# A change to a kernel

A Trainium2 kernel in raw Bass. Each change is traced through the code before it is run; then its result is given, and at the end why.

## The inputs

From the reference program:

~~~python
D_MODEL = 2048
BATCH = 1
SEQ = 512
DEPTH = 1
HEAD_DIM = 64
ATTN_HEADS = 16
ATTN_KV_HEADS = 4
ATTN_GROUP = ATTN_HEADS // ATTN_KV_HEADS
ATTN_WIDTH = ATTN_HEADS * HEAD_DIM
KV_WIDTH = ATTN_KV_HEADS * HEAD_DIM
WINDOW = 128
BLOCK = 128
RWKV_HEADS = 16
RWKV_HEAD_SIZE = 64
RWKV_WIDTH = RWKV_HEADS * RWKV_HEAD_SIZE
DECAY_RANK = 64
ICLR_RANK = 64
VRES_RANK = 32
GATE_RANK = 160
SHIFT_WIDTH = 3 * RWKV_WIDTH + DECAY_RANK + ICLR_RANK + GATE_RANK
FFN_HIDDEN = -(-8 * D_MODEL // (3 * 256)) * 256
IN_SPLITS = (ATTN_WIDTH, KV_WIDTH, KV_WIDTH, SHIFT_WIDTH, D_MODEL, D_MODEL)
N_IN = sum(IN_SPLITS)
NORM_EPS = 1e-5
LNX_EPS = 64e-5
kernel_name = 'hybrid_swa_sink_alibi_rwkv7_gated_swiglu'
_drawn_inputs = setup_inputs
def setup_inputs(seed: int = 0) -> dict:
    key = jax.random.key(seed)
    ks = jax.random.split(key, 32)
    L, D, C = DEPTH, D_MODEL, RWKV_WIDTH
    def nrm(k, shape, scale):
        return jax.random.normal(k, shape, jnp.float32) * scale
    def uni(k, shape, lo, hi):
        return jax.random.uniform(k, shape, jnp.float32, lo, hi)
    return {
        'x': nrm(ks[0], (BATCH, SEQ, D), 1.0),
        'norm_mix': 1.0 + nrm(ks[1], (L, D), 0.02),
        'norm_ffn': 1.0 + nrm(ks[2], (L, D), 0.02),
        'norm_final': 1.0 + nrm(ks[3], (D,), 0.02),
        'w_in': nrm(ks[4], (L, D, N_IN), D ** -0.5),
        'attn_sinks': nrm(ks[5], (L, ATTN_HEADS), 0.5),
        'tshift_mix': uni(ks[6], (L, SHIFT_WIDTH), 0.0, 1.0),
        'decay_up': nrm(ks[7], (L, DECAY_RANK, C), 0.1 * DECAY_RANK ** -0.5),
        'decay_bias': uni(ks[8], (L, C), -5.0, 1.0),
        'iclr_up': nrm(ks[9], (L, ICLR_RANK, C), 0.1 * ICLR_RANK ** -0.5),
        'iclr_bias': nrm(ks[10], (L, C), 0.1),
        'gate_up': nrm(ks[11], (L, GATE_RANK, C), GATE_RANK ** -0.5),
        'k_k': 0.85 + nrm(ks[12], (L, C), 0.05),
        'k_a': 1.0 + nrm(ks[13], (L, C), 0.05),
        'r_k': nrm(ks[14], (L, RWKV_HEADS, RWKV_HEAD_SIZE), 0.1),
        'lnx_w': 1.0 + nrm(ks[15], (L, C), 0.02),
        'lnx_b': nrm(ks[16], (L, C), 0.02),
        'vres_down': nrm(ks[17], (L - 1, D, VRES_RANK), D ** -0.5),
        'vres_mix': uni(ks[18], (L - 1, VRES_RANK), 0.0, 1.0),
        'vres_up': nrm(ks[19], (L - 1, VRES_RANK, C), VRES_RANK ** -0.5),
        'vres_bias': 1.0 + nrm(ks[20], (L - 1, C), 0.1),
        'w_branch_attn': nrm(ks[21], (L, ATTN_WIDTH, D), ATTN_WIDTH ** -0.5),
        'w_branch_rwkv': nrm(ks[22], (L, C, D), C ** -0.5),
        'w_out': nrm(ks[23], (L, D, D), D ** -0.5),
        'ffn_gate': nrm(ks[24], (L, D, FFN_HIDDEN), D ** -0.5),
        'ffn_up': nrm(ks[25], (L, D, FFN_HIDDEN), D ** -0.5),
        'ffn_down': nrm(ks[26], (L, FFN_HIDDEN, D), FFN_HIDDEN ** -0.5),
    }
def setup_inputs(seed=0):
    import zlib
    import numpy as np
    out = dict(_drawn_inputs(seed))
    spreads = {}
    factors = {'norm_mix': 4.288,
     'norm_ffn': 13.488,
     'norm_final': 25.405,
     'attn_sinks': 154.244,
     'decay_up': 22.786,
     'iclr_up': 4.41,
     'iclr_bias': 4.307,
     'k_k': 45.403,
     'k_a': 3.442,
     'lnx_w': 64.0,
     'lnx_b': 64.0}
    for name, (base, spread) in spreads.items():
        noise = np.random.default_rng([zlib.crc32(name.encode()), seed]).standard_normal(out[name].shape)
        drawn = base * np.exp(spread * noise) if base else spread * noise
        out[name] = __import__('jax').numpy.asarray(drawn.astype(out[name].dtype))
    for name, factor in factors.items():
        out[name] = (out[name] * factor).astype(out[name].dtype)
    return out
~~~

## The kernel

This version passes the check below. Parts that the changes do not touch are left out, as marked.

~~~python
import math
from contextlib import ExitStack
import numpy as np
import concourse.bass as bass
from concourse import mybir
P = 128
D_MODEL, T_SEQ = 2048, 512
KD = D_MODEL // P
HEADS, HD = 16, 64
KV_HEADS = 4
GROUP = HEADS // KV_HEADS
WIDTH = HEADS * HD
# ... lines 13 to 26 left out
FFN_HIDDEN = -(-8 * D_MODEL // (3 * 256)) * 256
GROUPS_F = 4
FG = FFN_HIDDEN // P // GROUPS_F
# ... lines 30 to 34 left out
DSLOT = FG * P
# ... lines 36 to 44 left out
OUT0 = MERGE0 + KD
DOWN0 = OUT0 + KD
CHUNK_F = 512
CHUNKS = FFN_HIDDEN // CHUNK_F
CT = CHUNK_F // P
# ... lines 50 to 58 stand in the diff
UNITS = 2 * NB
SPLIT_ROW = PAIRS + PAIRS // 2
ATT_FILL = ({"first": 8, "scores": 4, "probs0": 4, "probs1": 4, "out": 10},
            {"first": 8, "scores": 2, "probs0": 2, "probs1": 2, "out": 4})
FILL_TILE0 = (ATT_TILES, LOW0, RW0)
for _g in range(STAGES):
    assert (NB * (sum(ATT_FILL[_g].values()) - ATT_FILL[_g]["first"]) + ATT_FILL[_g]["first"]
# ... lines 66 to 73 left out
    return i * per + off, off % 2, i * (per // 2) + off // 2
def first_piece(s, q):
    return 2 * q + s + 1 if q < 2 else 5 + s
def down_index(g, m):
    return index(0, 2, DOWN0 + g * KD + m)
# ... lines 79 to 96 stand in the diff
    def __init__(self, nc, at):
        self.nc, self.at = nc, at
    def __call__(self, name, shape, dt=mybir.dt.float32):
        size = int(np.prod(shape)) * (1 if dt == mybir.dt.uint8 else 4)
        t = self.nc.alloc_sbuf_tensor_at(name, [P] + list(shape), dt, offset=self.at)
        self.at += -(-size // 32) * 32
        return t
def build_layer(nc, xT, w_slots, w_ups, w_gu, w_down, norms, pair_cst, low_mu,
# ... lines 105 to 108 left out
    MUL, ADD, SUB = ALU.mult, ALU.add, ALU.subtract
    V, A, PE = nc.vector, nc.scalar, nc.tensor
# ... lines 111 to 113 left out
    hidden_dram = nc.dram_tensor("hidden_dram", (CHUNKS, CT, P, T_SEQ), f32, kind="Internal").ap()
# ... lines 115 to 183 left out
    S, SA = rw("S", [P]), rw("SA", [P])
# ... lines 185 to 200 left out
    x2 = [late(f"x2_{i}", [T_SEQ]) for i in range(2)]
    sqacc = late("sqacc", [T_SEQ])
    def place(at, name, shape, dt=f32):
        return Arena(nc, keep.at - H_BYTES - W_BYTES + at * 1024)(name, shape, dt)
# ... lines 205 to 211 stand in the diff
    block_at = {11: 24, 12: 0, 22: 144, 21: 160}
    wblock = {b: place(block_at[b], f"wblock{b}", [CT, HK * P]) for b in block_at}
    ring_at = (40, 44, 16, 20)
    ring_hi = [place(ring_at[i], f"ring_hi{i}", [CT, P], f32r) for i in range(RING)]
    ring_lo = [place(ring_at[i] + 2, f"ring_lo{i}", [CT, P], f32r) for i in range(RING)]
    u2buf, u3buf, c22buf = (place(at, n, [2, CHUNK_F])
# ... lines 218 to 224 stand in the diff
    dn_lo = [place(at, f"dn_lo{i}", [DSLOT], f32r) for i, at in enumerate((194, 0))]
    G_raw = [place(at, f"G_raw{i}", [FG, T_SEQ]) for i, at in enumerate((48, 70))]
    G_lo = [place(at, f"G_lo{i}", [FG, T_SEQ], f32r) for i, at in enumerate((48, 70))]
    G_hi = [place(at, f"G_hi{i}", [FG, T_SEQ], f32r) for i, at in enumerate((104, 126))]
    resid = place(148, "resid", [KD, T_SEQ])
    facc, fsq = place(12, "facc", [T_SEQ]), place(14, "fsq", [T_SEQ])
    tail_sq, tail_scale = place(16, "tail_sq", [T_SEQ]), place(18, "tail_scale", [T_SEQ])
    tail_ms = [place(20 + i, f"tail_ms{i}", [2])[:] for i in range(2)]
    phase_end = Arena(nc, keep.at - H_BYTES - W_BYTES + 204 * 1024)
    assert max(rw.at, att.at, early.at, late.at, phase_end.at) <= nc.sbuf_usable_end
    with ExitStack() as ctx:
        def sem(name):
            return ctx.enter_context(nc.semaphore(name))
        dense = [ctx.enter_context(nc.psum_tensor(f"dense{i}", [P, T_SEQ], f32)) for i in range(2)]
# ... lines 239 to 252 left out
        ms_ready, rms_ready = sem("ms_ready"), sem("rms_ready")
# ... lines 254 to 297 left out
        block_loaded = {11: rows_loaded[0:2], 12: rows_loaded[2:4], 22: rows_loaded[4:6],
                        21: rows_loaded[6:8]}
        rows_before = {11: 48, 12: 48, 22: 32, 21: 32}
        sums_ready = sem("sums_ready")
        ring_hi_ready, ring_lo_ready, item_done = (
            sem("ring_hi_ready"), sem("ring_lo_ready"), sem("item_done"))
        c_ready, c_read, hid_turned = sem("c_ready"), sem("c_read"), sem("hid_turned")
        hid1_stored, hid2_stored = sem("hid1_stored"), sem("hid2_stored")
        resid_loaded = [sem(f"resid_loaded{q}") for q in range(2)]
        g_loaded, g_hi_ready, g_lo_ready = sem("g_loaded"), sem("g_hi_ready"), sem("g_lo_ready")
# ... lines 308 to 316 left out
        bank_a, bank_b, bank_c, bank_d = (R[0], R[1]), (R[4], R[5]), (dense[0], dense[1]), (R[2], R[3])
        def block_wait(engine, j, b, k):
            engine.wait_ge(block_loaded[b][2 * k // HK], rows_before[b] + 16 * (j + 1))
        def bank_of(j, product):
            if product in (6, 4):
                return bank_b
            if product in (5, 3):
                return bank_d
            return (bank_a, bank_c)[(j + (product == 7)) % 2]
# ... lines 326 to 337 left out
        def second_halves(ap, level):
            dims = "p t" if len(ap.shape) == 3 else "p"
            split = ap.rearrange(f"{dims} (g two n) -> {dims} g two n", two=2, n=2 << level)
# ... lines 341 to 355 left out
        def _(sp):
            def load(ix, src=None):
                n, s, _ = ix
                if not (isinstance(n, int) and n < 2):
                    sp.wait_ge(lo_ready, n - 1)
                if src is None:
                    sp.dma_start(raw[s][:], w_slots[n]).then_inc(raw_loaded[s], 16)
                else:
                    sp.dma_start(dn_raw[s][:], src).then_inc(raw_loaded[s], 16)
            def load_resid(q):
                tiles = slice(4 * q, 4 * q + 4)
                sp.dma_start(resid[:, tiles, :], x2_dram[tiles].rearrange("k p t -> p k t")
                             ).then_inc(resid_loaded[q > 0], 16)
            def g_rows(g):
                rows = hidden_dram[:].rearrange("j c p t -> (j c) p t")[g * FG:(g + 1) * FG]
                return rows.rearrange("k p t -> p k t")
# ... lines 372 to 417 left out
            with sp.Fori(1, KD // 2) as i:
                for u in range(2):
                    m = i * 2 + u
                    load(index(i, 2, MERGE0 + u))
# ... lines 422 to 424 left out
            for s in range(2):
                load(index(0, 2, OUT0 + s))
            sp.wait_ge(m_lo_ready, KD)
            for m in range(2):
                sp.dma_start(xin[m][:], xT[m]).then_inc(xin_loaded[m], 16)
            with sp.Fori(1, KD // 2) as i:
                for u in range(2):
                    m = i * 2 + u
# ... lines 433 to 446 stand in the diff
            sp.wait_ge(tile_done, DOWN0 - 1)
            load_block(0, 11)
            sp.wait_ge(tile_done, DOWN0)
            load_block(0, 12)
# ... lines 451 to 472 stand in the diff
                else:
# ... lines 474 to 482 stand in the diff
                    load(down_index(0, 2), w_down[2])
# ... lines 484 to 493 stand in the diff
                    if m == (4 if g == 0 else 2) and g + 1 < GROUPS_F:
                        if g == 0:
                            sp.wait_ge(item_done, CHUNKS * ITEMS)
                        else:
                            sp.wait_ge(tile_done, DOWN0 + g * KD)
                        sp.wait_ge(hid1_stored, 16 * CHUNKS)
                        sp.wait_ge(hid2_stored, 16 * CHUNKS)
                        sp.dma_start(G_raw[(g + 1) % 2][:], g_rows(g + 1)).then_inc(g_loaded, 16)
# ... lines 502 to 511 left out
        def _(pool):
# ... lines 513 to 540 left out
            for h in range(2):
                pool.wait_ge(scale_copied, h + 1)
                for m in range(POOL_OUT):
                    part = resid[:, m, time_half[h]]
# ... lines 545 to 547 left out
        def _(act):
# ... lines 549 to 555 left out
            def copy(dst, src, scale=1.0):
                return A.activation(dst, src, ACT.Copy, scale=scale)
            def split(ix, full=raw, high=whi):
                n, s, h = ix
                act.wait_ge(raw_loaded[s], h * 16 + 16)
                if not (isinstance(n, int) and n < 2):
                    act.wait_ge(tile_done, n - 1)
                copy(high[s][:], full[s][:]).then_inc(hi_ready, 1)
# ... lines 564 to 646 left out
            for i in range(PAIRS // 2):
                for u in range(2):
# ... lines 649 to 737 left out
                    if p == PAIRS - 1:
                        act.wait_ge(rows_free, 1)
                        for k in range(PAIRS):
                            act.wait_ge(rows_loaded[k // 2], 48)
                            copy(H_hi[:, k, :], att_rows[k][:]).then_inc(yb_hi, 1)
                    fill("y")
                    act.wait_ge(var_read, p + 2)
                    A.activation(tmp2[:], tmp2[:], ACT.Sqrt).then_inc(var_root, 1)
            for k in range(SPLIT_ROW, KD - 1):
                act.wait_ge(rows_loaded[k // 2], 32)
                copy(H_hi[:, k, :], ystage[:, k, :]).then_inc(yb_hi, 1)
            act.wait_ge(y_fin, PAIRS)
            copy(H_hi[:, KD - 1, :], bonus[:]).then_inc(yb_hi, 1)
            with act.Fori(0, KD // 2) as i:
                for u in range(2):
# ... lines 753 to 755 left out
                    copy(tile_of(M_hi, m), mrg[u][:]).then_inc(m_hi_ready, 1)
            def ring_high(j, product, k):
                w = item_of(j, product, k)
                if product == 1:
                    block_wait(act, j, 11, k)
                elif product == 3:
                    block_wait(act, j, 22, k)
                elif product == 2:
                    block_wait(act, j, 21, k)
                else:
                    act.wait_ge(sums_ready, sum_of(j, product, k))
                if w >= RING:
                    act.wait_ge(item_done, w - RING + 1)
                elif w >= 2:
                    act.wait_ge(tile_done, DOWN0)
                copy(ring_hi[w % RING][:], wsrc[product][:, :, k * P:(k + 1) * P]).then_inc(ring_hi_ready, 1)
            def h_halves(m):
                act.wait_ge(x2_ready, m + 1)
                k, bottom = m % HK, m // HK
# ... lines 775 to 778 left out
            def store_and_square(m):
                act.dma_start(x2_dram[m], x2[m % 2][:]).then_inc(x2_stored[m % 2], 16)
                act.wait_ge(acc_ready, m + 1)
                A.activation(R[2][:], x2[m % 2][:], ACT.Square).then_inc(x2sq_ready, 1)
            def s_early(k):
                for product in EARLY:
                    act.wait_ge(s_sums_ready, k + 1)
                    copy(S_hi[product][:, k, :], S_raw[product][:, k, :]).then_inc(s_hi_ready, 1)
            for m in range(KD - 1):
                if m + 2 < KD:
                    split(index(0, 2, OUT0 + m + 2))
# ... lines 790 to 793 left out
            ring_high(0, 1, 0)
            ring_high(0, 1, 1)
            h_halves(KD - 1)
            ring_high(0, 1, 2)
            ring_high(0, 1, 3)
            s_early(HK - 1)
            store_and_square(KD - 1)
            def s_late(product):
                act.wait_ge(tile_done, DOWN0)
# ... lines 803 to 815 stand in the diff
            for j in range(CHUNKS):
                last = j == CHUNKS - 1
                for k in range(HK):
# ... lines 819 to 871 stand in the diff
                A.activation(fsq[:], resid[:, m, :], ACT.Square).then_inc(fsq_ready, 1)
            for g in range(GROUPS_F):
                for m in range(KD):
                    if g * KD + m + 1 < GROUPS_F * KD:
# ... lines 876 to 882 stand in the diff
                    if g == GROUPS_F - 1 and 1 <= m < KD - 1:
                        last_square(m - 1)
            last_square(KD - 2)
            for m in range(POOL_OUT):
                done = copy(resid[:, m, :], resid[:, m, :], norm_g[:, 2, m:m + 1])
            done.then_inc(weighted, 1)
            for h in range(2):
                act.wait_ge(tail_fin, h + 1)
                A.activation(tail_sq[:, time_half[h]], resid[:, KD - 1, time_half[h]], ACT.Square
                             ).then_inc(tail_squared, 1)
                act.wait_ge(tail_mean, h + 1)
                A.activation(tail_ms[h], tail_ms[h], ACT.Sqrt).then_inc(tail_root, 1)
                act.wait_ge(tail_spread, h + 1)
                copy(tail_scale[:, time_half[h]], R[1][:, time_half[h]]).then_inc(scale_copied, 1)
        @block.vector
        def _(dve):
# ... lines 899 to 901 left out
            def fence():
                V.drain()
# ... lines 904 to 914 left out
            def add_square(k):
                dve.wait_ge(sq_ready, k + 1)
                fence()
                V.tensor_tensor(sqsum[:], sqsum[:], sq[k % 5][:], ADD).then_inc(sq_used, 1)
            for q in range(4):
                first_low(0, q)
                for k in range(4 * q, 4 * q + 4):
                    dve.wait_ge(h_hi_ready, k + 1)
                    V.scalar_tensor_tensor(H_lo[:, k, :], X[:, k, :], norm_g[:, 0, k:k + 1],
                                           H_hi[:, k, :].bitcast(f32), MUL, SUB).then_inc(h_lo_ready, 1)
# ... lines 925 to 931 left out
            V.tensor_tensor(wlo[0][:], raw[0][:], whi[0][:].bitcast(f32), SUB).then_inc(lo_ready, 1)
# ... lines 933 to 935 left out
            V.tensor_scalar(rstd1[:], R[0][:], 1.0 / D_MODEL, NORM_EPS, MUL, ADD).then_inc(ms_ready, 1)
            dve.wait_ge(rms_ready, 1)
# ... lines 938 to 964 left out
            for g in range(STAGES):
# ... lines 966 to 996 left out
                def normalise(d, e):
# ... lines 998 to 1005 left out
                    for h in range(GROUP):
                        p_h = probs[s][:, h, k0:2 * BLOCK]
                        last = V.tensor_scalar(p_h, p_h,
# ... lines 1009 to 1021 left out
            def block_constants():
# ... lines 1023 to 1027 left out
                for level in range(BASE_LEVELS):
                    fence()
                    part = second_halves(upper[:], level)
# ... lines 1031 to 1046 left out
            for i in range(PAIRS // 2):
                for u in range(2):
# ... lines 1049 to 1126 left out
                    for t in range(NB):
                        for e in range(2):
                            bank = g_bank(2 * t + e)
# ... lines 1130 to 1182 left out
                    for t in range(NB):
# ... lines 1184 to 1192 left out
                        if t + 1 < NB:
                            dve.wait_ge(m3_done, p * (NB - 1) + t + 1)
                            dve.wait_ge(sa_ready, p * (NB - 1) + t + 1)
                            for e in range(2):
                                d = slice(e * HD, e * HD + HD)
                                last = V.scalar_tensor_tensor(S[d, d], R[4][d, d], carry[d, t:t + 1],
# ... lines 1199 to 1250 left out
            def add_x2_square(m):
                dve.wait_ge(x2sq_ready, m + 1)
                V.tensor_tensor(sqacc[:], sqacc[:], R[2][:], ADD).then_inc(acc_ready, 1)
# ... lines 1254 to 1265 left out
            def s_early_low(k):
                for place_of, product in enumerate(EARLY):
                    dve.wait_ge(s_hi_ready, len(EARLY) * k + place_of + 1)
                    if product == 6:
                        fence()
                    V.tensor_tensor(S_lo[product][:, k, :], S_raw[product][:, k, :],
                                    S_hi[product][:, k, :].bitcast(f32), SUB).then_inc(s_lo_ready, 1)
            def ring_low(j, product, k):
                w = item_of(j, product, k)
                dve.wait_ge(ring_hi_ready, w + 1)
                V.tensor_tensor(ring_lo[w % RING][:], wsrc[product][:, :, k * P:(k + 1) * P],
                                ring_hi[w % RING][:].bitcast(f32), SUB).then_inc(ring_lo_ready, 1)
# ... lines 1278 to 1286 left out
            ring_low(0, 1, 0)
            ring_low(0, 1, 1)
            residual(KD - 1)
            ring_low(0, 1, 2)
            ring_low(0, 1, 3)
# ... lines 1292 to 1294 left out
            def of_tile(b, k):
                return wblock[b][:, :, k * P:(k + 1) * P]
            def t_one(j, k):
                block_wait(dve, j, 12, k)
                V.tensor_tensor(of_tile(11, k), of_tile(12, k), of_tile(11, k), SUB).then_inc(sums_ready, 1)
            def t_three(j, k):
                block_wait(dve, j, 22, k)
                V.tensor_tensor(of_tile(12, k), of_tile(22, k), of_tile(12, k), SUB).then_inc(sums_ready, 1)
            def t_two(j, k):
# ... lines 1304 to 1318 stand in the diff
                                       u3buf[:, a, :], MUL, MUL).then_inc(c_ready, 1)
            def g_low(g, t):
                dve.wait_ge(g_hi_ready, g * FG + t + 1)
                V.tensor_tensor(G_lo[g % 2][:, t, :], G_raw[g % 2][:, t, :],
                                G_hi[g % 2][:, t, :].bitcast(f32), SUB).then_inc(g_lo_ready, 1)
            for j in range(CHUNKS):
                last = j == CHUNKS - 1
                for k in range(HK):
# ... lines 1327 to 1368 stand in the diff
                        V.tensor_tensor(u2buf[:, k - 3, :], u2buf[:, k - 3, :], bank_b[k - 3][:], ADD
                                        ).then_inc(c_ready, 1)
                    if k in (5, 6):
                        fence()
                        if j:
                            dve.wait_ge(hid2_stored, 16 * j)
                        else:
                            for u in range(2):
# ... lines 1377 to 1417 stand in the diff
                    dve.wait_ge(resid_loaded[0], 16)
                if g == 0 and m == 4:
                    dve.wait_ge(resid_loaded[1], 48)
                dve.wait_ge(tile_done, n + 1)
                V.tensor_tensor(resid[:, m, :], resid[:, m, :], dense[s][:], ADD).then_inc(bank_read, 1)
            for g in range(GROUPS_F - 1):
                for m in range(KD):
                    down_tile(g, m)
                    first = 5 if g == 0 else 4
                    if first <= m < first + FG:
                        g_low(g + 1, m - first)
            V.memset(facc[:], 0.0)
            fence()
            for m in range(KD - 1):
# ... lines 1432 to 1434 left out
                V.tensor_tensor(facc[:], facc[:], fsq[:], ADD).then_inc(acc_ready, 1)
            def tail_down(h):
                dve.wait_ge(half_done, h + 1)
                part = resid[:, KD - 1, time_half[h]]
                V.tensor_tensor(part, part, last_bank[h][:, 0:HALF_T], ADD).then_inc(tail_fin, 1)
# ... lines 1440 to 1464 left out
        def _(pe):
# ... lines 1466 to 1502 left out
            for g in range(STAGES):
# ... lines 1504 to 1524 left out
                def turn(d, e):
# ... lines 1526 to 1528 left out
                    for half in range(0 if d else 1, 2):
                        bank = (R[5], R[0])[half]
# ... lines 1531 to 1563 left out
            for i in range(PAIRS // 2):
                for u in range(2):
# ... lines 1566 to 1645 left out
                    for at_level, level in enumerate(range(BASE_LEVELS, LEVELS)):
# ... lines 1647 to 1654 left out
                        for e in range(2):
                            for t in range(NB):
                                at = (e * NB + t) * CHUNK
                                for c in range(2):
                                    rows = heads[c]
# ... lines 1660 to 1679 left out
                    first, second = heads
# ... lines 1681 to 1756 left out
            def high_first(n, u):
                s, bank = (MERGE0 + u) % 2, halves[u][0]
# ... lines 1759 to 1800 left out
            def gate_up_items(j, product, ks):
                banks = bank_of(j, product)
                for k in ks:
                    w = item_of(j, product, k)
                    pe.wait_ge(ring_lo_ready, w + 1)
                    if j == 0 and product in EARLY:
                        pe.wait_ge(s_lo_ready, len(EARLY) * k + EARLY.index(product) + 1)
                    for a in range(2):
                        tok = slice(a * P, (a + 1) * P)
                        high, rest = ring_hi[w % RING], ring_lo[w % RING]
                        PE.matmul(banks[a][:], S_hi[product][:, k, tok], high[:],
                                  start=(k == 0 and product not in (3, 2)), stop=False, skip_group_check=True)
                        PE.matmul(banks[a][:], S_lo[product][:, k, tok], high[:],
                                  start=False, stop=False, skip_group_check=True)
                        done = PE.matmul(banks[a][:], S_hi[product][:, k, tok], rest[:],
                                         start=False, stop=(k == HK - 1), skip_group_check=True)
                    done.then_inc(item_done, 1)
            def turn_hidden(banks, buf):
                for c in range(CT):
                    for a in range(2):
                        at = c % 2 * HALF_T + a * P
                        done = PE.transpose(banks[c // 2][:, at:at + P], buf[:, a, c * P:(c + 1) * P], ident)
# ... lines 1823 to 1829 stand in the diff
                    for a in range(4):
                        done = PE.matmul(R[2][:, a:a + 1], sqacc[:, a * P:(a + 1) * P], ones[:, 0:1],
# ... lines 1832 to 1866 stand in the diff
            for g in range(GROUPS_F):
                for m in range(KD - 1 if g == GROUPS_F - 1 else KD):
# ... lines 1869 to 1876 stand in the diff
                        pe.wait_ge(g_lo_ready, g * FG + FG)
                        down_steps(g, m, [FG - 1]).then_inc(tile_done, 1)
# ... lines 1879 to 1886 stand in the diff
            def half_tile(h, k0, k1):
                bank, cols = last_bank[h][:, 0:HALF_T], time_half[h]
                for k in range(k0, k1):
                    wk = slice(k * P, (k + 1) * P)
                    PE.matmul(bank, w_last[:, wk], last_hi[:, k, cols], start=(k == 0), stop=False)
                    PE.matmul(bank, w_last[:, wk], last_lo[:, k, cols], start=False, stop=False)
                    done = PE.matmul(bank, w_last_lo[:, wk], last_hi[:, k, cols], start=False,
                                     stop=(k == FG - 1))
                if k1 == FG:
                    done.then_inc(half_done, 1)
            def tail_sums(h):
                pe.wait_ge(acc_ready, KD + 1 + KD - 1)
                pe.wait_ge(tail_squared, h + 1)
                for b in range(2):
                    tok = slice(h * HALF_T + b * P, h * HALF_T + (b + 1) * P)
# ... lines 1902 to 1913 left out
            pe.wait_ge(lo_ready, last + 1)
            pe.wait_ge(bank_read, last - OUT0 + 1)
# ... lines 1916 to 1950 left out
def kernel(**inputs):
# ... lines 1952 to 1955 left out
    at = np.cumsum([0, WIDTH, KV_WIDTH, KV_WIDTH, WIDTH, WIDTH, WIDTH, DECAY_RANK, ICLR_RANK,
                    GATE_RANK, D_MODEL, D_MODEL])
# ... lines 1958 to 1982 left out
    w_down = np.concatenate([_tiles(down[g]) for g in range(GROUPS_F)], 0)
# ... lines 1984 to 2006 left out
~~~

## The check

Each version is built for the chip and then run in the instruction-level simulator with its race detector on. The run must end, and the outputs must be finite and agree with the reference within bounds. A version can fail by a data race, a semaphore race, a deadlock, NaN or inf, wrong values, a read of memory that it has not written, or a refusal by the build. The simulator fills memory that was never written with NaN and refuses most reads of bytes that still belong to an earlier tile.

## Change 1, to the kernel above

~~~diff
--- before.py
+++ after.py
@@ -50,9 +50,9 @@
 HK = KD // 2
 HALF_T = T_SEQ // 2
 RING = 4
-PRODUCTS = (1, 7, 6, 5, 4, 3, 2)
+PRODUCTS = (1, 7, 5, 6, 2, 3, 4)
 ITEMS = HK * len(PRODUCTS)
-EARLY, LATE = (1, 7, 6), (5, 4, 3, 2)
+EARLY, LATE = (1, 7, 6), (5, 2, 3, 4)
 assert CHUNKS * CHUNK_F == FFN_HIDDEN and 2 * HK == KD
 C_MUK, C_MUR, C_MUV, C_DB, C_IB, C_KK, C_KA, C_RK, C_LW, C_LB = range(10)
 NCST = 10
@@ -79,18 +79,17 @@
 def item_of(j, product, k):
     return j * ITEMS + PRODUCTS.index(product) * HK + k
 def sum_of(j, product, k):
-    first = {5: k + 1 + max(k - 5, 0), 7: (2 * k + 7 if k < 3 else k + 9), 6: 2 * HK + k + 1,
-             4: 3 * HK + k + 1}[product]
+    first = {5: k + 1 + max(k - 6, 0), 7: (2 * k + 8 if k < 2 else k + 9), 6: 17 + k, 4: 25 + k}[product]
     return j * 4 * HK + first
-PARTS = ("u2", "u3", "c22", "c21", "hid2", "c12", "hid1")
+PARTS = ("u2", "u3", "c22", "c12", "hid1", "c21", "hid2")
 def part(j, name, a=1):
     return (j * len(PARTS) + PARTS.index(name)) * 2 + a + 1
 def copied(j, name, a=1):
     if name == "p1":
         return (10 * j - 1 if j else 1) + a
-    if name == "out1":
+    if name == "out2":
         return 10 * j + (11 if j + 1 < CHUNKS else 9) + a
-    return 10 * j + {"silu2": 3, "out2": 5, "silu1": 7}[name] + a
+    return 10 * j + {"silu1": 3, "out1": 5, "silu2": 7}[name] + a
 def after(j, product):
     return item_of(j, product, HK)
 class Arena:
@@ -205,7 +204,7 @@
     W_BYTES, H_BYTES = 6 * SLOT * 4, 2 * KD * T_SEQ * 4
     half_block = [HK, HALF_T]
     s_at = {1: 48, 7: 56, 6: 64, 5: 72, 4: 80, 3: 88, 2: 96}
-    s_hi_at = {1: 104, 7: 188, 6: 196, 5: 112, 4: 120, 3: 128, 2: 136}
+    s_hi_at = {1: 104, 7: 188, 6: 196, 5: 112, 2: 120, 3: 128, 4: 136}
     S_raw = {i: place(s_at[i], f"S_raw{i}", half_block) for i in PRODUCTS}
     S_lo = {i: place(s_at[i], f"S_lo{i}", half_block, f32r) for i in PRODUCTS}
     S_hi = {i: place(s_hi_at[i], f"S_hi{i}", half_block, f32r) for i in PRODUCTS}
@@ -218,7 +217,7 @@
                             for at, n in ((176, "u2buf"), (180, "u3buf"), (184, "c22buf")))
     rstd = small("rstd", [4])[:]
     assert small.at <= keep.at - H_BYTES - W_BYTES
-    wsrc = {1: wblock[11], 7: wblock[12], 6: wblock[12], 5: wblock[11], 4: wblock[12],
+    wsrc = {1: wblock[11], 7: wblock[12], 6: wblock[12], 5: wblock[11], 4: wblock[21],
             3: wblock[22], 2: wblock[21]}
     dn_raw = [place(at, f"dn_raw{i}", [DSLOT]) for i, at in enumerate((6, 24))]
     dn_hi = [place(at, f"dn_hi{i}", [DSLOT], f32r) for i, at in enumerate((188, 30))]
@@ -433,14 +432,15 @@
                     load(index(i, 2, OUT0 + u))
                     sp.wait_ge(x2_ready, m - 1)
                     sp.dma_start(xin[u][:], xT[m]).then_inc(xin_loaded[u], 16)
-            def load_block(j, b):
+            def block_rows(j, b, h):
                 up, bottom = (b % 10) - 1, b // 10 - 1
                 tiles = w_gu[2 * CT * j + up:2 * CT * (j + 1) + up - 1:2]
+                rows = slice((bottom * HK + h * HK // 2) * P, (bottom * HK + (h + 1) * HK // 2) * P)
+                return tiles[:, :, rows].rearrange("m p n -> p m n")
+            def load_block(j, b):
                 for h in range(2):
-                    rows = slice((bottom * HK + h * HK // 2) * P, (bottom * HK + (h + 1) * HK // 2) * P)
                     sp.dma_start(wblock[b][:, :, h * HK // 2 * P:(h + 1) * HK // 2 * P],
-                                 tiles[:, :, rows].rearrange("m p n -> p m n")
-                                 ).then_inc(block_loaded[b][h], 16)
+                                 block_rows(j, b, h)).then_inc(block_loaded[b][h], 16)
             def store_hidden(j, half, buf, stored):
                 sp.dma_start(hidden_dram[j][:, :, time_half[half]].rearrange("c p t -> p c t"),
                              buf[:].rearrange("p a (c t) -> p (a c) t", t=HALF_T)).then_inc(stored, 16)
@@ -451,22 +451,26 @@
             load_block(0, 22)
             load_block(0, 21)
             for j in range(CHUNKS):
+                more = j + 1 < CHUNKS
                 if j:
                     sp.wait_ge(c_read, copied(j - 1, "out1"))
-                    store_hidden(j - 1, 0, c22buf, hid1_stored)
-                more = j + 1 < CHUNKS
+                    store_hidden(j - 1, 0, u2buf, hid1_stored)
+                    sp.wait_ge(c_read, copied(j - 1, "out2"))
+                    store_hidden(j - 1, 1, u3buf, hid2_stored)
                 sp.wait_ge(ring_lo_ready, after(j, 5))
                 if more:
                     load_block(j + 1, 11)
-                sp.wait_ge(ring_lo_ready, after(j, 4))
+                else:
+                    load(down_index(0, 1), w_down[1])
+                    sp.wait_ge(hid1_stored, 16 * -(-FG // CT))
+                    sp.wait_ge(hid2_stored, 16 * -(-FG // CT))
+                    sp.wait_ge(ring_lo_ready, after(j, 2))
+                    sp.dma_start(G_raw[0][:], g_rows(0)).then_inc(g_loaded, 16)
+                sp.wait_ge(sums_ready, sum_of(j, 4, HK - 1))
                 if more:
                     load_block(j + 1, 12)
                 else:
                     load(down_index(0, 0), w_down[0])
-                    load(down_index(0, 1), w_down[1])
-                    sp.wait_ge(hid1_stored, 16 * -(-FG // CT))
-                    sp.wait_ge(hid2_stored, 16 * -(-FG // CT))
-                    sp.dma_start(G_raw[0][:], g_rows(0)).then_inc(g_loaded, 16)
                 sp.wait_ge(ring_lo_ready, after(j, 3))
                 if more:
                     load_block(j + 1, 22)
@@ -474,9 +478,7 @@
                     for s in range(2):
                         sp.wait_ge(x2_stored[s], 16 * (KD // 2 + 1))
                     load_resid(0)
-                sp.wait_ge(c_read, copied(j, "out2"))
-                store_hidden(j, 1, u3buf, hid2_stored)
-                sp.wait_ge(ring_lo_ready, after(j, 2))
+                sp.wait_ge(ring_lo_ready, after(j, 4))
                 if more:
                     load_block(j + 1, 21)
                 else:
@@ -484,10 +486,12 @@
                     load_resid(1)
                     load_resid(2)
             load(down_index(0, 3), w_down[3])
-            sp.wait_ge(hid_turned, 2 * CHUNKS)
+            sp.wait_ge(c_read, copied(CHUNKS - 1, "out1"))
+            store_hidden(CHUNKS - 1, 0, u2buf, hid1_stored)
+            sp.wait_ge(c_read, copied(CHUNKS - 1, "out2"))
+            store_hidden(CHUNKS - 1, 1, u3buf, hid2_stored)
+            sp.wait_ge(hid1_stored, 16 * CHUNKS)
             load_resid(3)
-            sp.wait_ge(c_read, copied(CHUNKS - 1, "out1"))
-            store_hidden(CHUNKS - 1, 0, c22buf, hid1_stored)
             for g in range(GROUPS_F):
                 for m in range(4 if g == 0 else 0, KD):
                     load(down_index(g, m), w_down[g * KD + m])
@@ -803,13 +807,18 @@
                 copy(S_hi[product][:], S_raw[product][:]).then_inc(s_hi_ready, 1)
             def silu_gate1(j, a):
                 act.wait_ge(item_done, after(j, 2))
+                bank = bank_of(j, 2)[a]
+                A.activation(bank[:], bank[:], ACT.Silu, scale=rstd[:, a:a + 1]).then_inc(c_read, 1)
+            def silu_gate2(j, a):
+                act.wait_ge(c_ready, part(j, "c21", a))
+                A.activation(u3buf[:, a, :], u3buf[:, a, :], ACT.Silu,
+                             scale=rstd[:, 2 + a:3 + a]).then_inc(c_read, 1)
+            def turned1_out(j, a):
                 act.wait_ge(hid_turned, 2 * j + 1)
-                A.activation(c22buf[:, a, :], bank_of(j, 2)[a][:], ACT.Silu, scale=rstd[:, a:a + 1]
-                             ).then_inc(c_read, 1)
-            def turned1_out(j, a):
+                copy(u2buf[:, a, :], bank_d[a][:]).then_inc(c_read, 1)
+            def turned2_out(j, a):
                 act.wait_ge(hid_turned, 2 * j + 2)
-                act.wait_ge(c_ready, part(j, "hid1"))
-                copy(c22buf[:, a, :], bank_b[a][:]).then_inc(c_read, 1)
+                copy(u3buf[:, a, :], bank_b[a][:]).then_inc(c_read, 1)
             def g_high(g, t):
                 act.wait_ge(g_loaded, 16 * (g + 1))
                 copy(G_hi[g % 2][:, t, :], G_raw[g % 2][:, t, :]).then_inc(g_hi_ready, 1)
@@ -819,53 +828,49 @@
                     if j or k >= 4:
                         ring_high(j, 1, k)
                     if j and k in (3, 4):
-                        silu_gate1(j - 1, k - 3)
+                        turned1_out(j - 1, k - 3)
+                    if j and k in (6, 7):
+                        silu_gate2(j - 1, k - 6)
                 for k in range(HK):
                     ring_high(j, 7, k)
-                    if k in (3, 4):
+                    if j == 0 and k == 0:
+                        s_late(5)
+                    if j == 0 and k == 4:
+                        act.wait_ge(ms_ready, 2)
+                        A.activation(rstd, rstd, ACT.Sqrt).then_inc(rms_ready, 1)
+                    if k in (6, 7):
                         act.wait_ge(item_done, after(j, 1))
                         if j:
-                            act.wait_ge(hid_turned, 2 * j)
-                        copy(u2buf[:, k - 3, :], bank_of(j, 1)[k - 3][:]).then_inc(c_read, 1)
-                    if j and k in (4, 5):
-                        turned1_out(j - 1, k - 4)
-                    if j == 0 and k == 5:
-                        act.wait_ge(ms_ready, 2)
-                        A.activation(rstd, rstd, ACT.Sqrt).then_inc(rms_ready, 1)
-                    if j == 0 and k == 6:
-                        s_late(5)
+                            act.wait_ge(hid1_stored, 16 * j)
+                        copy(u2buf[:, k - 6, :], bank_of(j, 1)[k - 6][:]).then_inc(c_read, 1)
+                for k in range(HK):
+                    ring_high(j, 5, k)
+                    if j and k in (1, 2):
+                        turned2_out(j - 1, k - 1)
+                    if j == 0 and k == 4:
+                        s_late(2)
                 for k in range(HK):
                     ring_high(j, 6, k)
                     if j == 0 and k == 2:
+                        s_late(3)
+                    if j == 0 and k == 6:
                         s_late(4)
-                    if j == 0 and k == 6:
-                        s_late(3)
                 for k in range(HK):
-                    ring_high(j, 5, k)
-                    if j == 0 and k == 2:
-                        s_late(2)
+                    ring_high(j, 2, k)
+                for k in range(HK):
+                    ring_high(j, 3, k)
+                    if k in (3, 4):
+                        silu_gate1(j, k - 3)
+                    if last and k >= 5:
+                        act.wait_ge(item_done, after(j, 2))
+                        g_high(0, k - 5)
                 for k in range(HK):
                     ring_high(j, 4, k)
-                for k in range(HK):
-                    ring_high(j, 3, k)
-                    if k in (5, 6):
-                        act.wait_ge(c_ready, part(j, "c21", k - 5))
-                        A.activation(u3buf[:, k - 5, :], u3buf[:, k - 5, :], ACT.Silu,
-                                     scale=rstd[:, 2 + k - 5:3 + k - 5]).then_inc(c_read, 1)
-                    if last and k == 3:
-                        split(down_index(0, 0), dn_raw, dn_hi)
-                    if last and k >= 4:
-                        act.wait_ge(item_done, after(j, 4))
-                        g_high(0, k - 4)
-                for k in range(HK):
-                    ring_high(j, 2, k)
-                    if last and k < FG - 4:
-                        g_high(0, k + 4)
-                    if k in (6, 7):
-                        act.wait_ge(hid_turned, 2 * j + 1)
-                        copy(u3buf[:, k - 6, :], bank_of(j, 7)[k - 6][:]).then_inc(c_read, 1)
+                    if last:
+                        g_high(0, k + 3)
+            split(down_index(0, 0), dn_raw, dn_hi)
             for a in range(2):
-                silu_gate1(CHUNKS - 1, a)
+                turned1_out(CHUNKS - 1, a)
             def last_square(m):
                 act.wait_ge(fin_ready, m + 1)
                 act.wait_ge(acc_ready, m + KD + 1)
@@ -876,7 +881,9 @@
                         split(index(0, 2, DOWN0 + g * KD + m + 1), dn_raw, dn_hi)
                     if g == 0 and m == 0:
                         for a in range(2):
-                            turned1_out(CHUNKS - 1, a)
+                            silu_gate2(CHUNKS - 1, a)
+                        for a in range(2):
+                            turned2_out(CHUNKS - 1, a)
                     first = 5 if g == 0 else 4
                     if g + 1 < GROUPS_F and first <= m < first + FG:
                         g_high(g + 1, m - first)
@@ -1304,15 +1311,19 @@
                 V.tensor_tensor(of_tile(12, k), of_tile(22, k), of_tile(11, k), SUB).then_inc(sums_ready, 1)
             def t_four(j, k):
                 block_wait(dve, j, 21, k)
-                V.tensor_tensor(of_tile(12, k), of_tile(12, k), of_tile(21, k), SUB).then_inc(sums_ready, 1)
+                V.tensor_tensor(of_tile(21, k), of_tile(12, k), of_tile(21, k), SUB).then_inc(sums_ready, 1)
             def s_late_low(place_of, product):
                 dve.wait_ge(s_hi_ready, len(EARLY) * HK + place_of + 1)
                 V.tensor_tensor(S_lo[product][:], S_raw[product][:], S_hi[product][:].bitcast(f32), SUB
                                 ).then_inc(s_lo_ready, 1)
             def hidden1(j, a):
                 dve.wait_ge(c_read, copied(j, "silu1", a))
-                V.scalar_tensor_tensor(u2buf[:, a, :], u2buf[:, a, :], rstd[:, a:a + 1], c22buf[:, a, :],
-                                       MUL, MUL).then_inc(c_ready, 1)
+                V.scalar_tensor_tensor(u2buf[:, a, :], u2buf[:, a, :], rstd[:, a:a + 1],
+                                       bank_of(j, 2)[a][:], MUL, MUL).then_inc(c_ready, 1)
+            def c_lower1(j, a):
+                dve.wait_ge(item_done, after(j, 4))
+                fence()
+                V.tensor_tensor(u3buf[:, a, :], u3buf[:, a, :], bank_b[a][:], SUB).then_inc(c_ready, 1)
             def hidden2(j, a):
                 dve.wait_ge(c_read, copied(j, "silu2", a))
                 V.scalar_tensor_tensor(c22buf[:, a, :], c22buf[:, a, :], rstd[:, 2 + a:3 + a],
@@ -1327,42 +1338,43 @@
                     if j or k >= 4:
                         ring_low(j, 1, k)
                     t_one(j, k)
-                    if k >= 5:
+                    if k >= 6:
                         fence()
-                        t_three(j, k - 5)
-                    if j and k in (5, 6):
-                        hidden1(j - 1, k - 5)
+                        t_three(j, k - 6)
+                    if j and k in (3, 4):
+                        c_lower1(j - 1, k - 3)
                 for k in range(HK):
                     ring_low(j, 7, k)
-                    if k + 3 < HK:
-                        t_three(j, k + 3)
-                    else:
-                        fence()
-                        t_two(j, k - 5)
-                    if j == 0 and k == 3:
+                    if k + 2 < HK:
+                        t_three(j, k + 2)
+                    if j and k in (1, 2):
+                        hidden2(j - 1, k - 1)
+                    if j == 0 and k == 1:
                         dve.wait_ge(ss_done, 2)
                         V.tensor_scalar(rstd, R[2][:, 0:4], 1.0 / D_MODEL, NORM_EPS, MUL, ADD
                                         ).then_inc(ms_ready, 1)
-                    if j == 0 and k == 7:
+                    if j == 0 and k == 3:
+                        s_late_low(0, 5)
+                    if j == 0 and k == 6:
                         dve.wait_ge(rms_ready, 2)
                         V.reciprocal(rstd, rstd)
-                        fence()
-                        s_late_low(0, 5)
+                for k in range(HK):
+                    ring_low(j, 5, k)
+                    fence()
+                    t_two(j, k)
+                    if j == 0 and k == 7:
+                        s_late_low(1, 2)
                 for k in range(HK):
                     ring_low(j, 6, k)
-                    if k + 3 < HK:
-                        t_two(j, k + 3)
-                    if j == 0 and k == 4:
-                        s_late_low(1, 4)
-                    if j == 0 and k == 7:
+                    if j == 0 and k == 5:
                         s_late_low(2, 3)
                 for k in range(HK):
-                    ring_low(j, 5, k)
-                    if k < 3:
+                    ring_low(j, 2, k)
+                    if j == 0 and k == 0:
+                        s_late_low(3, 4)
+                    if k in (1, 2):
                         fence()
-                        t_four(j, k)
-                    if j == 0 and k == 2:
-                        s_late_low(3, 2)
+                        t_four(j, k - 1)
                     if k in (3, 4):
                         dve.wait_ge(item_done, after(j, 6))
                         dve.wait_ge(c_read, copied(j, "p1", k - 3))
@@ -1377,41 +1389,36 @@
                                 dve.wait_ge(x2_stored[u], 16 * (KD // 2 + 1))
                         V.tensor_tensor(u3buf[:, k - 5, :], u2buf[:, k - 5, :], bank_of(j, 7)[k - 5][:], ADD
                                         ).then_inc(c_ready, 1)
-                for k in range(HK):
-                    ring_low(j, 4, k)
-                    if k + 3 < HK:
-                        t_four(j, k + 3)
-                    if k in (3, 4):
-                        dve.wait_ge(item_done, after(j, 5))
+                    if k == 7:
                         if j:
-                            dve.wait_ge(hid1_stored, 16 * j)
+                            dve.wait_ge(hid_turned, 2 * j)
                         fence()
-                        V.tensor_tensor(c22buf[:, k - 3, :], u3buf[:, k - 3, :], bank_d[k - 3][:], ADD
-                                        ).then_inc(c_ready, 1)
+                        for a in range(2):
+                            V.tensor_tensor(c22buf[:, a, :], u3buf[:, a, :], bank_d[a][:], ADD
+                                            ).then_inc(c_ready, 1)
                 for k in range(HK):
                     ring_low(j, 3, k)
-                    if k in (3, 4):
-                        dve.wait_ge(item_done, after(j, 4))
+                    if k + 2 < HK:
                         fence()
-                        V.tensor_tensor(u3buf[:, k - 3, :], u3buf[:, k - 3, :], bank_b[k - 3][:], SUB
-                                        ).then_inc(c_ready, 1)
-                    if k == 7:
-                        hidden2(j, 0)
+                        t_four(j, k + 2)
                     if last and k >= 5:
                         g_low(0, k - 5)
                 for k in range(HK):
-                    ring_low(j, 2, k)
-                    if k == 0:
-                        hidden2(j, 1)
+                    ring_low(j, 4, k)
                     if k in (3, 4):
                         dve.wait_ge(item_done, after(j, 3))
                         fence()
                         V.tensor_tensor(u2buf[:, k - 3, :], u2buf[:, k - 3, :], bank_d[k - 3][:], ADD
                                         ).then_inc(c_ready, 1)
+                    if k in (5, 6):
+                        fence()
+                        hidden1(j, k - 5)
                     if last:
                         g_low(0, k + 3)
             for a in range(2):
-                hidden1(CHUNKS - 1, a)
+                c_lower1(CHUNKS - 1, a)
+            for a in range(2):
+                hidden2(CHUNKS - 1, a)
             def down_tile(g, m):
                 n, s, _ = down_index(g, m)
                 if g == 0 and m == 0:
@@ -1823,7 +1830,7 @@
                 return done
             for j in range(CHUNKS):
                 if j:
-                    pe.wait_ge(c_read, copied(j - 1, "out2"))
+                    pe.wait_ge(c_ready, part(j - 1, "u3"))
                 gate_up_items(j, 1, range(HK))
                 if j == 0:
                     pe.wait_ge(acc_ready, KD + 1)
@@ -1832,35 +1839,33 @@
                                          start=True, stop=True)
                     done.then_inc(ss_done, 1)
                     pe.wait_ge(bank_read, 2 + KD)
-                else:
-                    pe.wait_ge(c_ready, part(j - 1, "hid1"))
-                    turn_hidden(bank_b, u2buf).then_inc(hid_turned, 1)
-                    pe.wait_ge(c_read, copied(j - 1, "silu1"))
-                gate_up_items(j, 7, range(HK))
+                gate_up_items(j, 7, range(4))
                 if j:
-                    pe.wait_ge(c_read, copied(j - 1, "out1"))
-                gate_up_items(j, 6, range(HK))
+                    pe.wait_ge(c_ready, part(j - 1, "hid2"))
+                    turn_hidden(bank_b, c22buf).then_inc(hid_turned, 1)
+                gate_up_items(j, 7, range(4, HK))
                 if j == 0:
                     pe.wait_ge(s_lo_ready, len(EARLY) * HK + 1)
                     pe.wait_ge(ms_ready, 2)
                 else:
-                    pe.wait_ge(c_ready, part(j - 1, "c12"))
+                    pe.wait_ge(c_read, copied(j - 1, "out1"))
                 gate_up_items(j, 5, range(HK))
+                if j:
+                    pe.wait_ge(c_read, copied(j - 1, "out2"))
+                gate_up_items(j, 6, range(HK))
                 if j == 0:
                     pe.wait_ge(s_lo_ready, len(EARLY) * HK + 2)
-                pe.wait_ge(c_ready, part(j, "u2"))
-                gate_up_items(j, 4, range(HK))
+                pe.wait_ge(c_read, copied(j, "p1"))
+                gate_up_items(j, 2, range(HK))
                 if j == 0:
                     pe.wait_ge(s_lo_ready, len(EARLY) * HK + 3)
                 pe.wait_ge(c_ready, part(j, "c22"))
                 gate_up_items(j, 3, range(HK))
                 if j == 0:
                     pe.wait_ge(s_lo_ready, len(EARLY) * HK + 4)
-                pe.wait_ge(c_read, copied(j, "p1"))
-                gate_up_items(j, 2, range(3))
-                pe.wait_ge(c_ready, part(j, "hid2"))
-                turn_hidden(bank_of(j, 7), c22buf).then_inc(hid_turned, 1)
-                gate_up_items(j, 2, range(3, HK))
+                gate_up_items(j, 4, range(HK))
+                pe.wait_ge(c_ready, part(j, "hid1"))
+                turn_hidden(bank_d, u2buf).then_inc(hid_turned, 1)
             def down_steps(g, m, ks):
                 n, s, _ = down_index(g, m)
                 return steps(s, dense[s], ks, 0, FG - 1, G_hi[g % 2], G_lo[g % 2], dn_hi, dn_lo)
@@ -1869,8 +1874,6 @@
                     n, s, _ = down_index(g, m)
                     pe.wait_ge(lo_ready, n + 1)
                     pe.wait_ge(bank_read, n - OUT0 + 1)
-                    if g == 0 and m == 0:
-                        pe.wait_ge(c_read, copied(CHUNKS - 1, "out2"))
                     if m == 0:
                         pe.wait_ge(g_lo_ready, g * FG + FG - 1)
                         down_steps(g, m, range(FG - 1))
@@ -1879,8 +1882,8 @@
                     else:
                         down_steps(g, m, range(FG)).then_inc(tile_done, 1)
                     if g == 0 and m == 0:
-                        pe.wait_ge(c_ready, part(CHUNKS - 1, "hid1"))
-                        turn_hidden(bank_b, u2buf).then_inc(hid_turned, 1)
+                        pe.wait_ge(c_ready, part(CHUNKS - 1, "hid2"))
+                        turn_hidden(bank_b, c22buf).then_inc(hid_turned, 1)
             last, s_last, _ = down_index(GROUPS_F - 1, KD - 1)
             last_hi, last_lo, w_last, w_last_lo = (
                 G_hi[(GROUPS_F - 1) % 2], G_lo[(GROUPS_F - 1) % 2], dn_hi[s_last], dn_lo[s_last])
~~~

### Trace

1. The diff, hunk by hunk.
- `PRODUCTS` becomes (1,7,5,6,2,3,4) and `LATE` (5,2,3,4).
- `sum_of`, `PARTS`, `copied`: new counts for `sums_ready`, `c_ready`, `c_read`.
- `s_hi_at`: S_hi[2] at 120 KiB, S_hi[4] at 136. `wsrc[4]` becomes `wblock[21]`.
- SP: `block_rows` is factored out. Loads of blocks 11, 12, 21, the hidden stores, `G_raw[0]`, `dn_raw` and `resid` get new or recounted waits.
- ACT: `silu_gate1` works in PSUM in place; `silu_gate2`, `turned1_out`, `turned2_out` move.
- DVE: `t_four` writes block 21, `t_two` moves to the product 5 loop, and `c_lower1`, `hidden1`, `hidden2` move.
- PE: new waits; turns go to bank_d from `u2buf` and to bank_b from `c22buf`.

2. Does `sum_of` match the DVE order? In the product 1 loop t_one(0..5) give 1..6. At k=6, t_one(6)=7 and t_three(0)=8. At k=7, t_one(7)=9 and t_three(1)=10. The formulas give 7, 9, 8 and 10. t_three(2..7) give 11..16, which is `k+9`. t_two gives 17..24, t_four 25..32. All agree.

3. `c_read` for j=0: p1 1,2 and silu1 3,4. During j=1: out1(0) 5,6; silu2(0) 7,8; p1(1) 9,10; out2(0) 11,12; silu1(1) 13,14. `copied` gives the same, and `out2` of the last chunk is 9+a with no p1 between. `c_ready` runs u2, u3, c22, c12, hid1, c21, hid2, two each, as in `PARTS`.

4. Is block 21 overwritten while product 2 still reads it? `t_four(j,0)` runs after `ring_low(j,2,1)`, which waits for `ring_hi_ready` of that item, so ACT has finished item (2,0). The last t_four calls fall in the product 3 loop, after every `ring_low(j,2,k)`. The in-place write is ordered.

5. Is block 12 safe? t_three(k) follows t_one(k). t_two(k) writes it after all of `ring_low(j,7,*)`. t_four reads it after the product 6 ring loops. The reload waits for `sums_ready` at `sum_of(j,4,HK-1)` = 32(j+1), so the last reader is covered.

6. Block 11 has these readers: rings of products 1 and 5, t_one, and t_two, whose body is `V.tensor_tensor(of_tile(12, k), of_tile(22, k), of_tile(11, k), SUB)`. The new DVE loop is `ring_low(j, 5, k)`, `fence()`, `t_two(j, k)`. SP reloads after `sp.wait_ge(ring_lo_ready, after(j, 5))`. For j=0, product 5 has index 2, so after = 24. Item (5,7) is w=23, and its `ring_low` raises `ring_lo_ready` to 24. That instruction precedes `t_two(0,7)` on DVE.
   So at value 24 SP may issue `load_block(1, 11)`, whose h=1 half writes columns 4*P to 8*P of every row of `wblock[11]`. `t_two(0,7)` reads columns 7*P to 8*P there, after the drain. Which line could hold the DMA back?

7. SP's preceding waits at j=0 are the initial loads; `if j:` is skipped. At j>0 it waits for `copied(j-1,"out1")` and `"out2"`, ACT work of the previous chunk. None depends on `t_two(j,7)`. Its own increment, `sums_ready` to 24, is awaited by SP only inside `sum_of(j,4,7)`, after the block 11 load. Between `load_block`'s two halves there is no wait. `t_two` holds no wait of its own. The drain is on DVE only. No path orders the read before the write.
   The old schedule ended t_two in the product 6 loop, before the product 5 ring, so count `after(j,5)` then covered it. The move removed that cover.

8. The DMA's latency may let the read finish first, leaving values right, but that is timing and not a semaphore. At the last chunk, `load(down_index(0, 1), w_down[1])` writes `dn_raw[1]` at 24 KiB, 5.5 KiB long, also over row m=0, tile 7 of block 11, after the same wait.

9. Block 22: t_two's last read precedes the product 3 ring, and the reload waits `after(j,3)`. Ordered. Block 21 reload waits `after(j,4)`, past all t_four. Ordered.

10. PSUM: products 1 and 2 share the bank; product 2 starts after `copied(j,"p1")` and accumulates. Product 3 accumulates onto product 5 in bank_d after c22. Product 4 restarts bank_b after c22, hence after u2. Product 1 of j+1 takes product 7's bank after part(j,"u3"). Product 7 of j+1 takes bank_of(j,2), and PE has already waited for hid1 before `turn_hidden(bank_d, u2buf)`. Product 5 waits out1, product 6 waits out2. No conflict appears.

11. Buffers: `u2buf` is refilled after `hid1_stored` 16*j; u3 after `hid2_stored`; `c22buf` after `hid_turned` 2*j. `G_raw[0]` covers 48 to 70 KiB (S of 1, 7, 6); `ring_lo_ready` at after(j,2) implies, through RING=4, that PE finished product 6. `G_hi[0]` at 104 to 126 waits for `item_done` after(j,2), covering S_hi of 1, 5, 2. `load_resid(3)` over `u2buf` waits for `hid1_stored` 16*CHUNKS.

12. Could it stop earlier by deadlock? At j=0 PE product 5 needs `ms_ready` 2, set by DVE at product 7 k=1 after `ss_done`, which follows product 1. At the tail ACT splits down tile 0, copies out1, splits tile 1 (raw loaded early) and runs silu2, which frees DVE's hidden2; PE's second turn follows tile 0. No cycle is found.

13. Weighing: counts, banks and the tail close. The block 11 reload against `t_two(j,7)` is unordered from chunk 0 on every schedule. The likely first report is this SBUF race between the DMA write and the DVE read.

Verdict before the run: it fails with a data race (chance of passing: 6 in 100).

### Result

The version failed with a data race.

~~~text
RaceCondition: Single-core race (core 0)
WRITE(wblock11_187) without proper synchronization with prior op READ(wblock11_187) which is DVE instruction #1303, but this WRITE is only synchronized with DVE instructions through #1302. The current op is SDMA packets on HWDGE queue of SP (qSPDynamicHW) engines 0,1,2,3,4,5,6,7,8,9,10,11,12,13,14,15 (#189 on engine 0).
Prior Instruction I-7832 : DVE TensorTensor out=[dt.float32@wblock12_188_set+896:[[4096, 128], [1024, 4], [1, 128]]] in=[dt.float32@wblock22_189_set+896:[[4096, 128], [1024, 4], [1, 128]], dt.float32@wblock11_187_set+896:[[4096, 128], [1024, 4], [1, 128]]] op=AluOpType.subtract  update:S[sums_ready]++1
Current Instruction I-547 :  SP DMACopy out=[dt.float32@wblock11_187_set+512:[[4096, 128], [1024, 4], [1, 512]]] in=[dt.float32@w_gu_set+2097664:[[2048, 128], [524288, 4], [1, 512]]] queue=qSPDynamicHW mode=Copy oob_is_err=True cce_op=AluOpType.bypass single_packet=False ant_dge_precooked=True  update:S[rows_loaded1]+=16
~~~

## Trying a fix

Steps 6 and 7 found it. DVE #1303 is `t_two(0, 7)`, the `sums_ready` TensorTensor reading `wblock11` at +896. SP's DMA is the `h=1` half of `load_block(1, 11)`, at +512, covered only through #1302, the `ring_low(0, 5, 7)` that `after(j, 5)` counts.

~~~diff
--- before.py
+++ after.py
@@ -459,4 +459,5 @@
                     store_hidden(j - 1, 1, u3buf, hid2_stored)
                 sp.wait_ge(ring_lo_ready, after(j, 5))
+                sp.wait_ge(sums_ready, sum_of(j, 6, HK - 1))
                 if more:
                     load_block(j + 1, 11)
~~~

`sum_of(j, 6, HK - 1)` is 32j + 24, the increment of `t_two(j, 7)`, so both the block 11 reload and the last chunk's load into `dn_raw[1]` follow the final read. That DVE work needs only blocks SP issued earlier, so no cycle appears. Recounted reloads of blocks 12, 22 and 21 already cover their readers. The remaining risk is a second fault in the reordered tail or in left-out lines. Chance of passing: 83 in 100.

The patched version failed with a data race.

~~~text
RaceCondition: Single-core race (core 0)
WRITE(dn_raw0_203) without proper synchronization with prior op READ(wblock12_188) which is DVE instruction #2327, but this WRITE is only synchronized with DVE instructions through #2326. The current op is SDMA packets on HWDGE queue of SP (qSPDynamicHW) engines 0,1,2,3,4,5,6,7,8,9,10,11,12,13,14,15 (#288 on engine 0).
Prior Instruction I-10092 : DVE TensorTensor wait:S[ring_hi_ready]>=585 out=[dt.float32r@ring_lo0_195_set:[[512, 128], [1, 512]]] in=[dt.float32@wblock12_188_set:[[4096, 128], [1024, 4], [1, 128]], dt.float32@ring_hi0_191_set:[[512, 128], [1, 512]]] op=AluOpType.subtract  update:S[ring_lo_ready]++1
[cut]
~~~

### A second try, on top of the first

The block 11 race is gone; the first patch held but misnamed the slot, and a fault hidden behind it shows. The prior read waits `ring_hi_ready` >= 585, so its item is 584 = 10*56 + 24: `ring_low(10, 6, 0)`, DVE #2327, reading `wblock12`. The SP DMA into `dn_raw0` is covered only through #2326, `t_two(10, 7)`; the rest is cut. Only `load(down_index(0, 1), w_down[1])` stands at that point, so tile 1 uses slot 0: `index` takes `off % 2`, and `DOWN0` must be odd. `dn_raw[0]` at 6 KiB lies in block 12; `dn_raw[1]` at 24 lies in block 11. The change's split of the two loads set this off. Each load needs the wait for its own block: tile 0 after `sum_of(j, 6, HK - 1)`, tile 1 after `sum_of(j, 4, HK - 1)`. Swapping them keeps both early.

~~~diff
--- before.py
+++ after.py
@@ -463,5 +463,5 @@
                     load_block(j + 1, 11)
                 else:
-                    load(down_index(0, 1), w_down[1])
+                    load(down_index(0, 0), w_down[0])
                     sp.wait_ge(hid1_stored, 16 * -(-FG // CT))
                     sp.wait_ge(hid2_stored, 16 * -(-FG // CT))
@@ -472,5 +472,5 @@
                     load_block(j + 1, 12)
                 else:
-                    load(down_index(0, 0), w_down[0])
+                    load(down_index(0, 1), w_down[1])
                 sp.wait_ge(ring_lo_ready, after(j, 3))
                 if more:
~~~

Tile 0 now lands in `dn_raw[1]` after the last read of block 11, and tile 1 in `dn_raw[0]` after `t_four(10, 7)`, the last read of block 12. Semaphore counts per slot stay the same, and ACT needs tile 1 only at m = 0 of the down stage, so no cycle appears. `dn_hi[1]` at 30 KiB follows through `raw_loaded[1]`. What remains is an unseen fault in the tail. Chance of passing: 82 in 100.

The patched version passed the check.

The pass confirms that the two waits, with the down tiles swapped, leave no race that the check reports; the patched version was not run on a chip. The patch cures both faults. The overlap of the block 11 reload with `t_two(j, 7)` is given up, and tile 1 now loads later. The kept `after(j, 5)` wait adds no order. The first try's "last chunk's load into `dn_raw[1]`" is false: that load wrote `dn_raw[0]`. Its sentence that the DVE work needs "only blocks SP issued earlier" is too narrow: for j > 0 that work also waits, through ACT's copy into `u2buf`, for the `hid1_stored` store, which SP issues before this wait as well. The line that sets `MERGE0`, and with it `DOWN0`, is left out, so the slot of each down tile is read from the message and not from the code.

## Why change 1 failed

Two rules decide the case, both from the simulator's messages. First, a DMA write must be ordered after the last read of its bytes, and a count raised by an earlier instruction does not do that. In the first kernel `t_two` ended in the product 6 loop, before the product 5 ring, so `after(j, 5)` covered it.

Second, a load that lands inside another buffer needs the wait for the readers of that buffer, and the slot decides which buffer it is. `dn_raw[0]` lies in block 12 and `dn_raw[1]` in block 11. In the first kernel both down tiles were loaded after `after(j, 4)`, at a time when the product 4 ring was the last reader of block 12, so either slot was safe. The change gave each tile its own wait and paired them the wrong way round.

A chip has no such ordering either. The overlap depends on timing, and the Trainium skill's overview calls unsynchronised access to the same memory a real hazard. Wrong values on a chip are possible; this was not run on one.

The trace in hindsight. The forecast was right. Steps 6 and 7 decided it, with the right pair, halves and count 24.

Step 8 guesses a slot: it says `load(down_index(0, 1), w_down[1])` "writes `dn_raw[1]` at 24 KiB". The first try's run shows that this load writes `dn_raw[0]` at 6 KiB, inside block 12, while the product 6 ring has still to read that block. The failing version held this second race behind the first. Step 5, which checks only the reload of block 12, and step 13, which says that the tail closes, both missed it. The patched version loads tile 1 only after `sum_of(j, 4, HK - 1)`, so it does not have it.

Step 12 rests partly on left-out lines, among them those that raise `lo_ready` for the down tiles. The pass of the patched version supports its lack of deadlock and the count, PSUM and buffer steps.

To carry over. When a helper that reads a buffer moves behind the instruction whose semaphore count releases that buffer for a DMA reload, check that the reload waits on a count raised by the helper's last read, or by an instruction ordered after it. When loads that shared one wait are split, work out from the slot arithmetic which buffer each one overwrites, and give it the wait for that buffer's readers.
